# A change to a kernel

A Trainium2 kernel in raw Bass. Each change is traced through the code before it is run; then its result is given, and at the end why.

## The inputs

From the reference program:

~~~python
D_MODEL = 1024
BATCH = 1
SEQ = 256
DEPTH = 4
N_MIXERS = 3
N_MLA_LAYERS = (DEPTH + 2) // 3
N_SWA_LAYERS = (DEPTH + 1) // 3
N_FOX_LAYERS = DEPTH // 3
BLOCK = 128
NEG_INF = -1e30
RMS_EPS = 1e-6
LN_EPS = 1e-5
DEEPNORM_ALPHA = (2 * DEPTH) ** 0.25
DEEPNORM_BETA = (8 * DEPTH) ** -0.25
MLA_HEADS = 16
MLA_NOPE_DIM = 64
MLA_ROPE_DIM = 32
MLA_V_DIM = 64
MLA_Q_RANK = 384
MLA_KV_RANK = 256
ROPE_THETA = 10000.0
MLA_WIDTH = MLA_HEADS * MLA_V_DIM
MLA_IN = MLA_Q_RANK + MLA_KV_RANK + MLA_ROPE_DIM + MLA_WIDTH
SWA_Q_HEADS = 16
SWA_KV_HEADS = 4
SWA_GROUP = SWA_Q_HEADS // SWA_KV_HEADS
SWA_HEAD_DIM = 64
WINDOW = 128
SWA_WIDTH = SWA_Q_HEADS * SWA_HEAD_DIM
SWA_KV_WIDTH = SWA_KV_HEADS * SWA_HEAD_DIM
SWA_IN = 2 * SWA_WIDTH + 2 * SWA_KV_WIDTH
FOX_HEADS = 16
FOX_HEAD_DIM = 64
FOX_WIDTH = FOX_HEADS * FOX_HEAD_DIM
FOX_IN = 4 * FOX_WIDTH + FOX_HEADS
DEPTH_2 = 1
POOL_WINDOWS = (2, 4, 8, 16)
POOL_GROUPS = len(POOL_WINDOWS)
POOL_WIDTH = D_MODEL // 2
EPS = 1e-6
def setup_inputs(seed=0):
    out = dict(first_inputs(seed))
    for name, value in second_inputs(seed + 1).items():
        if name != "x":
            out[name + "_2"] = value
    return out
def setup_inputs(seed=0):
    import zlib
    import numpy as np
    out = dict(_drawn_inputs(seed))
    spreads = {}
    factors = {'mla_q_norm': 8.0,
     'mla_kv_norm': 8.0,
     'swa_sinks': 8.0,
     'b_ada_2': 4.449,
     'norm_mix_g_2': 8.0,
     'pool_scale_2': 3.227,
     'norm_ffn_g_2': 23.878,
     'norm_final_g_2': 7.813}
    for name, (base, spread) in spreads.items():
        noise = np.random.default_rng([zlib.crc32(name.encode()), seed]).standard_normal(out[name].shape)
        drawn = base * np.exp(spread * noise) if base else spread * noise
        out[name] = jnp.asarray(drawn.astype(out[name].dtype))
    for name, factor in factors.items():
        out[name] = (out[name] * factor).astype(out[name].dtype)
    return out
~~~

## The kernel

This version passes the check below. Parts that the changes do not touch are left out, as marked.

~~~python
import concourse.bass as bass
import numpy as np
from concourse import mybir
from contextlib import ExitStack
F32 = mybir.dt.float32
F32R = mybir.dt.float32r
U32 = mybir.dt.uint32
BF16 = mybir.dt.bfloat16
ALU = mybir.AluOpType
ACT = mybir.ActivationFunctionType
AX = mybir.AxisListType
P = 128
S = 256
B = S // P
D = 1024
KD = D // P
DEPTH = 4
ALPHA = float((2 * DEPTH) ** 0.25)
# ... lines 19 to 21 left out
HEADS = 16
HD = 64
Q_RANK, KV_RANK, ROPE = 384, 256, 32
MLA_DK = HD + ROPE
MLA_IN = Q_RANK + KV_RANK + ROPE + D
LATENT = Q_RANK + KV_RANK
MLA_GATE = LATENT + ROPE
# ... lines 29 to 31 left out
MOBA_HEADS = 8
AW = MOBA_HEADS * HD
# ... lines 34 to 37 left out
GT = 4
NKEYS = 128
TOPK = 16
HK = PEER_HEADS * TOPK
COLS = 512
CK = 4
CHUNK = CK * COLS
PIECE = CHUNK // 2
PACE = 15
PK = CK // 2
RAW = 2
# ... lines 49 to 54 stand in the diff
KEPT = [("ident", P), ("iota", NKEYS), ("zeros", P)]
TABLES = KEPT + [("causal", 384), ("dist", 384), ("ones", S),
                 ("mcos", 32), ("msin", 32), ("bcos", 16), ("bsin", 16), ("headrow", HEADS)]
KEPT_W = sum(n for _, n in KEPT)
TABLE_W = sum(n for _, n in TABLES)
# ... lines 60 to 63 left out
def tables():
# ... lines 65 to 73 left out
    parts = {
        "ident": np.eye(P), "causal": np.concatenate([own, zero, own], 1),
        "dist": np.concatenate([i - j - own, i - j + WINDOW - prev, i - j - own], 1),
        "iota": np.broadcast_to(j, (P, P)), "ones": np.ones((P, S)),
# ... lines 78 to 88 left out
def pool_bands():
    out = np.zeros((PG, S, S), np.float32)
    for g, w in enumerate(POOL_WINDOWS):
        for t in range(S):
            lo = max(t + 1 - w, 0)
            out[g, lo:t + 1, t] = np.float32(1.0) / np.float32(min(t + 1, w))
            out[g, t, t] -= 1.0
    return np.ascontiguousarray(out.reshape(PG, B, P, S).transpose(2, 1, 0, 3)).reshape(P, B * PG * S)
class Unit:
    def __init__(self, plan, kind, dst, how, ktiles=KD, cols=COLS, pieces=0, k0=0, col0=0, tiles=4, width=P, pair=None):
        self.kind, self.dst, self.how = kind, dst, how
# ... lines 100 to 102 left out
        self.pair = self.n % PAIRS if pair is None else pair
        same = [u for u in plan if u.pair == self.pair]
        self.before = same[-1] if same else None
        last = plan[-1].count if plan else {"act": 0, "dve": 0}
        self.count = dict(last)
        self.pieces_done = (plan[-1].pieces_done if plan else 0) + pieces
        self.fulls = (plan[-1].fulls if plan else 0) + (pieces == 0)
        self.part_count = []
        for engine, _ in how:
# ... lines 112 to 121 left out
def build(nc, x_in, stream, table_in, bands_in, ln_in, mla_norm_in, sinks_in, wf_in, bf_in, c_in, bada_in, g2_in,
          pool_w_in, pool_scale_in, aug_in, keys_in, x_spill, mod_rows, out):
    n_chunks = stream.shape[0]
    with ExitStack() as ctx:
        def sb(name, shape, dt=F32):
            return ctx.enter_context(nc.sbuf_tensor(name, shape, dt))
        def sem(name):
            return ctx.enter_context(nc.semaphore(name))
# ... lines 130 to 134 left out
        arena = sb("arena", [P, ARENA])
# ... lines 136 to 152 left out
        banks = ctx.enter_context(nc.psum_tensor("banks", [P, 8, COLS], F32))
# ... lines 154 to 174 left out
        mla = dict(h=cut(0, B, MLA_IN), q=cut(3392, B, HEADS * MLA_DK), kv=cut(6464, B, HEADS * 2 * HD),
                   k=cut(10560, B, HEADS * MLA_DK), qT=cut(13632, HEADS, S), kT=cut(17728, HEADS, S),
                   o=cut(10560, B, D), tmp=cut(27200, 4, HEADS, 16), g=cut(28224, LATENT))
        attn = dict(qT=cut(0, KD, S), kT=cut(2048, KD, S), v=cut(4096, B, D), gate=cut(6144, B, D),
# ... lines 179 to 182 left out
        moba = dict(mod=cut(0, 6, D), h=cut(6144, B, D), u=cut(8192, B, AW), q=cut(9216, B, AW), k=cut(10240, B, AW),
# ... lines 184 to 231 left out
        layers = []
        for l in range(DEPTH):
            kind = ("mla", "swa", "fox")[l % 3]
            L = dict(kind=kind, l=l)
            L["xT"] = split_turn_units(KD)
            if kind == "mla":
                L["w_in"] = token_units(mla["h"], MLA_IN)
                L["cT"] = split_turn_units(5)
                L["q_up"] = token_units(mla["q"], HEADS * MLA_DK, ktiles=3, pieces=2)
                L["kv_up"] = [Unit(plan, "token", [heads_of(b, c, c + COLS // P) for b in range(B)], HEADS2, pieces=1, ktiles=2, k0=3)
                              for c in range(0, HEADS, COLS // P)]
                L["kT"] = turn_units(mla["kT"], HEADS, MLA_DK)
                L["qT"] = turn_units(mla["qT"], HEADS, MLA_DK)
                L["late"] = L["qT"][2:]
                L["oT"] = split_turn_units(KD)
            elif kind == "swa":
                L["q"] = feature_units(attn["qT"], KD, [("act", "scaled"), ("dve", "scaled")])
                L["kv"] = [Unit(plan, "mixed", [attn["kT"][:, 0:2], attn["v"][:, :, 0:256]], COPY2, pieces=4)]
                L["gate"] = token_units(attn["gate"], D, SILU2)
                L["late"] = L["gate"]
                L["oT"] = split_turn_units(KD)
            else:
                L["q"] = feature_units(attn["qT"], KD)
                L["f"] = [Unit(plan, "own", [forget[:, 0]], [("dve", "add_bias")])]
                L["k"] = feature_units(attn["kT"], KD)
                L["v"] = token_units(attn["v"], D)
                L["gate"] = token_units(attn["gate"], D, SILU2)
                L["late"] = L["gate"]
                L["oT"] = split_turn_units(KD)
            L["chunks"] = (plan[-1].pieces_done - (layers[-1]["out"][-1].pieces_done if layers else 0)) // 2
# ... lines 262 to 264 left out
            L["ada"] = ada_units()
            layers.append(L)
        M = dict(kind="moba", l=DEPTH)
        M["hT"] = split_turn_units(KD)
        M["u"] = token_units(moba["u"], AW)
        M["q"] = token_units(moba["q"], AW)
        M["k"] = token_units(moba["k"], AW)
        M["v"] = token_units(moba["v"], AW)
        def pool_mix():
            return [Unit(plan, "own", [(0, 2), (2, 4)], [("both", "pool_scale")] * 2)]
        def gate_units(lo, hi):
            return [Unit(plan, "token", [moba["gates"][:, b, c:c + COLS] for b in range(B)], SIGM2, pieces=4) for c in range(lo, hi, COLS)]
        M["gates"] = gate_units(0, 2 * COLS)
        M["qT"] = turn_units(moba["qT"], 4)
        M["kT"] = turn_units(moba["kT"], 4)
        M["diffT"] = [Unit(plan, "own", [moba["diffT"][:, 0:2], moba["diffT"][:, 2:4]], COPY2)]
        M["gates"] += gate_units(2 * COLS, 4 * COLS)
        M["mixT"] = pool_mix()
        M["pool"] = [Unit(plan, "token", [moba["m"][:, b, c * COLS:(c + 1) * COLS] for b in range(B)], [("dve", "gate_pool")] * 2,
                          ktiles=4, pieces=2, col0=c) for c in range(2)]
        M["oT"] = split_turn_units(4, t_at=4)
        M["attn"] = [Unit(plan, "token", [moba["m"][:, b, c * COLS:(c + 1) * COLS] for b in range(B)], [("dve", "gate_attn")] * 2,
# ... lines 287 to 295 left out
        kept_loaded = sem("kept_loaded")
        x_loaded, tables_loaded, ln_loaded, norm_loaded = sem("x_loaded"), sem("tables_loaded"), sem("ln_loaded"), sem("norm_loaded")
        spilled, keys_loaded, end_loaded = sem("spilled"), sem("keys_loaded"), sem("end_loaded")
        piece_hi, piece_lo, hidden_hi, hidden_lo = sem("piece_hi"), sem("piece_lo"), sem("hidden_hi"), sem("hidden_lo")
        fox_loaded, moba_loaded, g2_loaded = sem("fox_loaded"), sem("moba_loaded"), sem("g2_loaded")
        piece_landed = [sem(f"piece_landed{s}") for s in range(RAW * CK // PK)]
        piece_used, unit_full = sem("piece_used"), sem("unit_full")
        evac_act, evac_dve = sem("evac_act"), sem("evac_dve")
        x_ready, x_half, h_half = sem("x_ready"), sem("x_half"), sem("h_half")
        ln_used = sem("ln_used")
        dve_order, act_order = sem("dve_order"), sem("act_order")
        var_ready, dev_ready = sem("var_ready"), sem("dev_ready")
        squares_ready, latent_ready, gate_silu = sem("squares_ready"), sem("latent_ready"), sem("gate_silu")
        q_roped, k_roped, k_built = sem("q_roped"), sem("k_roped"), sem("k_built")
# ... lines 310 to 316 stand in the diff
        bada_loaded, sum_cleared, ada_used = sem("bada_loaded"), sem("sum_cleared"), sem("ada_used")
        ada_summed = sem("ada_summed")
        c_silu, h_ready, merged_ready = sem("c_silu"), sem("h_ready"), sem("merged_ready")
        eps_ready = sem("eps_ready")
        shifted_ready, exp_ready, pick_ready = sem("shifted_ready"), sem("exp_ready"), sem("pick_ready")
        a_taken = sem("a_taken")
        wf_split = sem("wf_split")
        key_matched = sem("key_matched")
        hot_ready, g_full, g_taken = sem("hot_ready"), sem("g_full"), sem("g_taken")
        rms_ready, stored = sem("rms_ready"), sem("stored")
        evac_sem = {"act": evac_act, "dve": evac_dve}
        def wait_full(eng, unit):
            if unit.pieces:
                eng.wait_ge(piece_used, unit.pieces_done)
            else:
                eng.wait_ge(unit_full, unit.fulls)
        def wait_put(eng, units):
            for e in ("act", "dve"):
                counts = [part[e] for u in units for part in u.part_count if e in part]
                if counts:
                    eng.wait_ge(evac_sem[e], max(counts))
# ... lines 338 to 340 left out
        ADA_CHUNKS = ADA_UNITS * KD // CK
        ADA_LANDED = 16 * DEPTH * ADA_CHUNKS // RAW
        n_pieces = 2 * (n_chunks - DEPTH * ADA_CHUNKS)
        FIRST_U = n_pieces - 2 * NKEYS
        FIRST_V = n_pieces - NKEYS
        HALF = NKEYS // 2
        @block.sync
        def _(sp):
# ... lines 349 to 351 left out
            for L in layers:
# ... lines 353 to 372 left out
            with sp.Fori(at // RAW, n_chunks // RAW) as turn:
                for s in range(RAW):
                    for half in range(2):
                        sp.wait_ge(piece_lo, 2 * RAW * turn - 2 * RAW + 2 * s + half + 1 - 2 * DEPTH * ADA_CHUNKS)
# ... lines 377 to 381 left out
            sp.wait_ge(stored, 16 * B)
        @block.gpsimd
        def _(pool):
            def load(dst, src, signal):
                pool.dma_start(dst, src).then_inc(signal, 16)
# ... lines 387 to 392 stand in the diff
                x1, x2 = q[:, :, HD:HD + 16], q[:, :, HD + 16:]
                cos, sin = (const(name)[:, 16 * b:16 * b + 16].unsqueeze(1).broadcast_to([P, HEADS, 16]) for name in ("mcos", "msin"))
                tmp = [mla["tmp"][:, t] for t in range(4)]
                if turned[0]:
                    pool.wait_ge(queries_turned, turned[0])
                pool.tensor_tensor(tmp[0], x1, cos, ALU.mult)
                pool.tensor_tensor(tmp[1], x2, sin, ALU.mult)
                pool.tensor_tensor(tmp[2], x2, cos, ALU.mult)
                pool.tensor_tensor(tmp[3], x1, sin, ALU.mult).then_inc(queries_turned, 1)
# ... lines 402 to 407 left out
            load(mla["g"], rows(mla_norm_in[0]), norm_loaded)
# ... lines 409 to 412 left out
            for l in range(DEPTH):
# ... lines 414 to 420 left out
                if layers[l]["kind"] == "fox":
# ... lines 422 to 429 left out
                    own = const("causal")[:, 0:P].unsqueeze(1).broadcast_to([P, HEADS, P])
                    for part in (0, 2):
                        pool.tensor_tensor(forget_mask[:, :, part], forget_mask[:, :, part], own, ALU.add).then_inc(f_masked, 1)
                if layers[l]["kind"] == "mla":
                    pool.wait_ge(tables_loaded, 16)
                    pool.wait_ge(k_roped, l // 3 + 1)
                    wait_put(pool, layers[l]["q_up"])
# ... lines 437 to 444 stand in the diff
                    load(moba["ps"], pool_scale_in, moba_loaded)
                for i in range(ADA_UNITS):
                    n = ADA_UNITS * l + i
                    wait_put(pool, [layers[l]["ada"][i // 2]])
                    pool.dma_start(mod_rows[:, n * COLS:(n + 1) * COLS], ada_sum[i][0:1]).then_inc(mod_stored, 16)
                if l < DEPTH - 1:
                    pool.wait_ge(ln_used, l + 1)
                    load(ln_gb.rearrange("p a n -> p (a n)"), rows(ln_in[l + 1]), ln_loaded)
                if l == DEPTH - 2:
                    load(mla["g"], rows(mla_norm_in[1]), norm_loaded)
            pool.wait_ge(ln_used, DEPTH)
            load(moba["bands"].rearrange("p a b n -> p (a b n)"), bands_in, moba_loaded)
            pool.wait_ge(mod_stored, 16 * DEPTH * ADA_UNITS)
            load(moba["mod"][:, 3:6].rearrange("p a n -> p (a n)"), rows(mod_rows[0, 3 * D:]), mod_loaded)
# ... lines 459 to 462 left out
            pool.wait_ge(x_ready, DEPTH + 1)
# ... lines 464 to 470 left out
        def _(pe):
            piece = [0]
            def bank_free(unit):
                if unit.before is not None and unit.pair < PAIRS:
# ... lines 475 to 486 left out
            def project(unit, late=()):
# ... lines 488 to 490 left out
                for _ in range(unit.pieces):
# ... lines 492 to 494 left out
                    for kt in range(min(PK, unit.ktiles - k)):
                        first, last = k == 0, k == unit.ktiles - 1
                        a = unit.k0 + k
                        if unit.kind == "token":
# ... lines 499 to 501 left out
                        elif unit.kind == "feature":
# ... lines 503 to 516 left out
            def turn(unit, src):
                bank_free(unit)
                for t in range(unit.tiles):
                    for b in range(B):
                        c = (unit.col0 + t) * unit.width
                        mm = pe.transpose(bank_of(unit, t // 2)[0:unit.width, (t % 2) * S + b * P:(t % 2) * S + (b + 1) * P],
                                          src[:, b, c:c + unit.width], ident)
# ... lines 524 to 544 left out
            def ada_rows(l):
                pe.wait_ge(ada_summed, ADA_UNITS * (l + 1))
                pe.wait_ge(out_taken, heads_done[0])
# ... lines 548 to 575 left out
            def attention(heads, q, k, v, ada=0, late=(), beside=()):
                g0 = heads_done[0]
                def turn_probs(h):
                    g = g0 + h
                    pe.wait_ge(probs_ready, g + 1)
                    if g >= 1:
                        pe.wait_ge(probsT_ready, g)
                    for c in range(3):
                        mm = pe.transpose(banks[:, 6, c * P:(c + 1) * P], probs[:, g % 2, c * P:(c + 1) * P], ident)
                    mm.then_inc(probsT_full, 1)
                def outputs(h):
                    g = g0 + h
                    pe.wait_ge(probsT_ready, g + 1)
                    if g >= 1:
                        pe.wait_ge(out_taken, g)
                    o = banks[:, 7, 0:2 * HD]
                    pt = probsT[:, g % 2]
                    pe.matmul(o[:, 0:HD], pt[:, 0:P], v(h, 0), start=True, stop=True, skip_group_check=True)
                    pe.matmul(o[:, HD:2 * HD], pt[:, P:2 * P], v(h, 0), start=False, stop=False, skip_group_check=True)
                    pe.matmul(o[:, HD:2 * HD], pt[:, 2 * P:3 * P], v(h, 1), start=False, stop=True,
                              skip_group_check=True).then_inc(out_full, 1)
                for i in range(heads + 2):
                    if ada and i == 0:
                        wait_put(pe, late[:1])
                        ada_chunk(0)
                    if beside and i == 2:
                        wait_put(pe, late)
                    if i != 1 and max(i + 1, 2) < heads:
                        scores(max(i + 1, 2), q, k)
                    if ada and i == 5:
                        wait_put(pe, late)
                    if i % 2 == 1 and 2 <= i // 2 <= ada:
                        ada_chunk(i // 2 - 1)
                    if 1 <= i <= heads:
                        turn_probs(i - 1)
                    if i >= 2:
                        outputs(i - 2)
                    if 0 <= i - 2 < 4 * len(beside):
                        project_half(beside[(i - 2) // 4], (i - 2) % 4)
                heads_done[0] += heads
            pe.wait_ge(x_loaded, 16)
            pe.wait_ge(kept_loaded, 16)
            for L in layers:
# ... lines 619 to 624 left out
                if L["kind"] == "mla":
# ... lines 626 to 628 left out
                    for u in L["cT"]:
                        turn(u, mla["h"])
# ... lines 631 to 634 left out
                    for u, ready in zip(L["kT"], L["kv_up"]):
                        wait_put(pe, [ready])
                        turn(u, mla["k"])
                    pe.wait_ge(q_roped, l // 3 + 1)
                    for u in L["qT"][:2]:
                        turn(u, mla["q"])
                    wait_put(pe, L["kT"] + L["qT"][:1])
                    queries, keys = lambda h: mla["qT"][0:MLA_DK, h], lambda h: mla["kT"][0:MLA_DK, h]
                    first_scores(queries, keys)
                    for u in L["qT"][2:]:
                        turn(u, mla["q"])
                    wait_put(pe, L["qT"][1:2])
                    attention(HEADS, queries, keys, lambda h, b: mla["kv"][:, b, 2 * HD * h + HD:2 * HD * (h + 1)],
                              ada=ADA_CHUNKS, late=L["late"])
                    o = mla["o"]
                elif L["kind"] == "swa":
                    for i, u in enumerate(L["q"] + L["kv"] + L["gate"][:1]):
# ... lines 652 to 655 left out
                    queries = lambda h: attn["qT"][half(h):half(h) + HD, h // 8 * 4 + h % 4]
                    keys = lambda h: attn["kT"][half(h):half(h) + HD, h // 8]
                    first_scores(queries, keys)
                    project(L["gate"][1])
                    attention(HEADS, queries, keys,
                              lambda h, b: attn["v"][:, b, HD * (h // SWA_GROUP):HD * (h // SWA_GROUP + 1)],
                              ada=ADA_CHUNKS, late=L["late"])
                    o = attn["o"]
                else:
# ... lines 665 to 673 left out
                    for u in L["k"] + L["v"] + L["gate"][:1]:
                        project(u)
                    wait_put(pe, L["q"] + L["k"] + L["v"])
                    queries = lambda h: attn["qT"][HD * (h % 2):HD * (h % 2 + 1), h // 2]
                    keys = lambda h: attn["kT"][HD * (h % 2):HD * (h % 2 + 1), h // 2]
                    first_scores(queries, keys)
                    project(L["gate"][1])
                    attention(HEADS, queries, keys, lambda h, b: attn["v"][:, b, HD * h:HD * (h + 1)],
                              ada=ADA_CHUNKS, late=L["late"])
# ... lines 683 to 689 stand in the diff
                    project(u, L["oT"][1:] if i == 0 else ())
                ada_rows(l)
            for c, u in enumerate(M["hT"]):
                pe.wait_ge(h_half, c + 1)
                turn(u, moba["h"])
# ... lines 695 to 698 left out
            for u in M["qT"]:
                turn(u, moba["q"])
            pe.wait_ge(k_built, 3)
            for u in M["kT"]:
                turn(u, moba["k"])
# ... lines 704 to 707 left out
            for g in range(PG):
                for b in range(B):
                    mm = pe.matmul(bank_of(unit, g // 2)[:, (g % 2) * S:(g % 2 + 1) * S], moba["u"][:, b, g * P:(g + 1) * P],
                                   moba["bands"][:, b, g], start=(g % 2 == 0 and b == 0), stop=(b == B - 1), skip_group_check=True)
# ... lines 712 to 714 left out
            queries = lambda h: moba["qT"][HD * (h % 2):HD * (h % 2 + 1), h // 2]
            keys = lambda h: moba["kT"][HD * (h % 2):HD * (h % 2 + 1), h // 2]
# ... lines 717 to 721 left out
            for g in range(PG):
                mm = pe.matmul(bank_of(unit, g // 2)[:, (g % 2) * S:(g % 2 + 1) * S], moba["pw"][:, g], moba["diffT"][:, g],
# ... lines 724 to 726 left out
            attention(MOBA_HEADS, queries, keys, lambda h, b: moba["v"][:, b, HD * h:HD * (h + 1)], late=M["mixT"], beside=M["pool"])
            pe.wait_ge(out_taken, heads_done[0])
            for u in M["oT"]:
                turn(u, moba["o"])
            wait_put(pe, M["oT"])
            for u in M["attn"]:
                project(u)
            pe.wait_ge(merged_ready, 1)
            for u in M["mT"]:
                turn(u, moba["m"])
# ... lines 737 to 756 left out
            def first_table(j, s):
# ... lines 758 to 760 left out
                for k in range(KD):
                    mm = parts_product(banks[:, s, 0:S], [x[:, k] for x in w], [xT_hi[:, k], xT_lo[:, k]], k == 0, k == KD - 1)
                mm.then_inc(piece_used, 1)
            def gates(m, s):
                pe.wait_ge(hot_ready, m + s + 1)
                pe.wait_ge(g_taken, m + s + 1)
                for t in range(GT):
                    for part in range(3):
                        mm = pe.matmul(banks[:, 4 + s % 2, t * HALF:(t + 1) * HALF], hot2[:, s % 2, t // 2, :, t % 2], hot1[:, s % 2, part, t // 2, :, t % 2],
# ... lines 770 to 785 left out
            pe.wait_ge(out_taken, heads_done[0])
# ... lines 787 to 806 left out
        def _(act):
# ... lines 808 to 816 left out
            def split_ahead(pieces):
                while done[0] < pieces + RING:
                    if done[0] >= RING:
                        act.wait_ge(piece_used, done[0] - RING + 1)
                    earlier = sum(done[0] >= L["out"][0].pieces_done - L["out"][0].pieces + RING for L in layers)
                    split_piece(done[0] // RING * RING, done[0] % RING, earlier * ADA_LANDED // DEPTH)
                    done[0] += 1
# ... lines 824 to 827 left out
            def evacuate_only(unit):
                for part, (engine, how) in enumerate(unit.how):
# ... lines 830 to 835 left out
                    if how == "keys_values":
                        src = bank_of(unit, part).rearrange("p (h d) -> p h d", d=2 * HD)
                        act.activation(dst[0], src[:, :, 0:HD], ACT.Copy)
                        act.activation(dst[1], src[:, :, HD:], ACT.Copy).then_inc(evac_act, 1)
                        continue
                    if how == "pool_scale":
                        act.wait_ge(moba_loaded, 48)
                        for t in range(2):
                            ins = act.activation(xT_hi[:, dst[0] + t], bank_of(unit, part)[:, t * S:(t + 1) * S], ACT.Copy,
                                                 scale=moba["ps"][:, dst[0] + t:dst[0] + t + 1])
# ... lines 846 to 848 left out
                    src = bank_of(unit, part)[0:dst.shape[0], 0:n]
                    if len(dst.shape) == 3:
                        src = src.rearrange("p (a n) -> p a n", a=dst.shape[1])
                    if how == "scaled":
                        act.activation(dst, src, ACT.Copy, scale=HD ** -0.5).then_inc(evac_act, 1)
                        continue
                    fn = {"copy": ACT.Copy, "split": ACT.Copy, "silu": ACT.Silu, "sigmoid": ACT.Sigmoid}[how]
                    act.activation(dst, src, fn).then_inc(evac_act, 1)
            heads_done = [0]
            def attention(heads, kind, last_gate=None, mix=None, beside=()):
                g0 = heads_done[0]
                before = beside[0].pieces_done - beside[0].pieces if beside else 0
                for i in range(heads + 1):
                    if i < heads:
                        g = g0 + i
                        act.wait_ge(max_ready, g + 1)
                        if g >= 2:
                            act.wait_ge(probsT_full, g - 1)
                        if g >= 4:
                            act.wait_ge(out_taken, g - 3)
                        if kind == "swa":
                            act.activation(sink_exp[:, g % 4], neg_max[:, g % 4], ACT.Exp, bias=sink[:, i:i + 1])
                        for b, (lo, hi) in enumerate(((0, P), (P, 3 * P))):
                            ins = act.activation(probs[:, g % 2, lo:hi], s_sb[:, g % 2, lo:hi], ACT.Exp,
                                                 bias=neg_max[:, g % 4, b:b + 1], accum_out=row_sum[:, g % 4, b:b + 1])
                        ins.then_inc(probs_ready, 1)
                    if i >= 1:
                        g = g0 + i - 1
                        act.wait_ge(probsT_full, g + 1)
                        if g >= 2:
                            act.wait_ge(out_full, g - 1)
                        act.activation(probsT[:, g % 2], banks[:, 6, 0:384], ACT.Copy).then_inc(probsT_ready, 1)
                    if i == 2 and last_gate is not None:
                        split_ahead(last_gate.pieces_done)
                    if i == 0 and mix is not None:
                        evacuate_only(mix)
                        split_ahead(mix.pieces_done)
                    if beside and i >= 4 and i % 2 == 0:
                        split_ahead(before + i // 2 - 1)
                heads_done[0] += heads
            def deviation(n, scale, eps, src):
                act.wait_ge(var_ready, n)
                act.activation(small[:, 0:B], src, ACT.Sqrt, bias=small[:, eps:eps + 1], scale=scale).then_inc(dev_ready, 1)
# ... lines 892 to 895 left out
            for L in layers:
# ... lines 897 to 900 left out
                if L["kind"] == "mla":
# ... lines 902 to 909 left out
                    act.activation(small[:, 14:16], small[:, 10:12], ACT.Sqrt, bias=small[:, 5:6],
                                   scale=1.0 / KV_RANK).then_inc(squares_ready, 1)
# ... lines 912 to 917 left out
                    ins.then_inc(gate_silu, 1)
# ... lines 919 to 952 left out
            def mean_square(x):
# ... lines 954 to 958 left out
                act.activation(small[:, 0:B], small[:, 8:8 + B], ACT.Sqrt, bias=small[:, 5:6], scale=1.0 / D).then_inc(dev_ready, 1)
            act.wait_ge(x_ready, DEPTH)
# ... lines 961 to 971 left out
            act.wait_ge(x_ready, DEPTH + 1)
# ... lines 973 to 1015 left out
            act.wait_ge(x_ready, DEPTH + 2)
            for b in range(B):
                link(act.activation(y_end[:, b], x_end[:, b], ACT.Square, accum_out=small[:, 8 + b:9 + b]))
            act.activation(small[:, 0:B], small[:, 8:8 + B], ACT.Sqrt, bias=small[:, 5:6], scale=1.0 / D).then_inc(dev_ready, 1)
        @block.vector
        def _(dve):
# ... lines 1022 to 1039 left out
            def split_ahead(pieces):
                while done[0] < pieces + RING:
                    split_next()
            def evacuate(unit):
                split_ahead(unit.pieces_done - 1)
                evacuate_only(unit)
                split_ahead(unit.pieces_done)
            def evacuate_only(unit):
                for part, (engine, how) in enumerate(unit.how):
# ... lines 1049 to 1053 left out
                    if engine == "both":
                        dve.wait_ge(evac_act, unit.part_count[part]["act"])
                        lo, hi = dst
                        if how == "split":
                            ins = dve.tensor_tensor(xT_lo[:, lo:hi], bank[:, 0:(hi - lo) * S].rearrange("p (a n) -> p a n", a=hi - lo),
                                                    xT_hi[:, lo:hi].bitcast(F32), ALU.subtract)
                        else:
                            dve.wait_ge(moba_loaded, 48)
                            for t in range(2):
                                ins = dve.scalar_tensor_tensor(out=xT_lo[:, lo + t], in0=bank[:, t * S:(t + 1) * S],
                                                               scalar=moba["ps"][:, lo + t:lo + t + 1],
                                                               in1=xT_hi[:, lo + t].bitcast(F32), op0=ALU.mult, op1=ALU.subtract)
                        ins.then_inc(evac_dve, 1)
                        continue
                    if how == "keys_values":
                        src = bank.rearrange("p (h d) -> p h d", d=2 * HD)
                        dve.tensor_copy(dst[0], src[:, :, 0:HD])
                        dve.tensor_copy(dst[1], src[:, :, HD:]).then_inc(evac_dve, 1)
                        continue
                    n = int(np.prod(dst.shape[1:]))
                    src = bank[0:dst.shape[0], 0:n]
                    if len(dst.shape) == 3:
                        src = src.rearrange("p (a n) -> p a n", a=dst.shape[1])
                    if how == "copy":
                        ins = dve.tensor_copy(dst, src)
                    elif how == "three_parts":
                        link(dve.tensor_copy(picked[:, 2], src[:, 0]))
                        link(dve.tensor_tensor(g_rest, src[:, 0], picked[:, 2], ALU.subtract))
                        link(dve.tensor_copy(picked[:, 3], g_rest))
                        ins = dve.tensor_tensor(picked[:, 4], g_rest, picked[:, 3], ALU.subtract)
                    elif how == "scaled":
                        ins = dve.tensor_scalar(dst, src, HD ** -0.5, None, ALU.mult)
                    elif how == "residual":
                        ins = dve.scalar_tensor_tensor(out=dst, in0=dst, scalar=ALPHA, in1=src, op0=ALU.mult, op1=ALU.add)
                    elif how == "add_bias":
                        ins = dve.tensor_scalar(dst, src, bf[:, 0:1], None, ALU.add)
                    elif how == "gate_pool":
                        c = unit.col0 * COLS
                        ins = dve.tensor_tensor(dst, src, moba["gates"][:, part, c:c + COLS], ALU.mult)
                    elif how == "gate_attn":
                        dve.wait_ge(evac_dve, unit.part_count[part]["dve"] - 1)
                        c = D + unit.col0 * COLS
                        link(dve.tensor_tensor(gated[:, 0], src, moba["gates"][:, part, c:c + COLS], ALU.mult))
                        ins = dve.tensor_tensor(dst, dst, gated[:, 0], ALU.add)
                    elif how == "gate1":
                        dve.wait_ge(evac_dve, unit.part_count[part]["dve"] - 1)
                        link(dve.tensor_tensor(gated[:, 0], src, moba["mod"][:, 2, unit.col0:unit.col0 + COLS], ALU.mult))
# ... lines 1101 to 1103 left out
            gated = s_sb[:, :, :].rearrange("p a n -> p (a n)")[:, 0:COLS].unsqueeze(1)
            def ada_unit(n):
                dve.wait_ge(ada_used, 2 * n + 2)
                dve.wait_ge(bada_loaded, 16 * ADA_UNITS * (n // ADA_UNITS + 1))
                t = ada_sum[n % ADA_UNITS]
# ... lines 1109 to 1115 stand in the diff
                def scale_mask(h):
                    g = g0 + h
                    dve.wait_ge(scores_full, g + 1)
                    if g >= 2:
                        dve.wait_ge(probs_ready, g - 1)
                    raw_scores = banks[:, 4 + g % 2, 0:384]
                    if kind == "swa":
                        slope = float(2.0 ** (-8.0 * (h + 1) / HEADS))
                        ins = dve.scalar_tensor_tensor(out=s_sb[:, g % 2], in0=const("dist"), scalar=-slope, in1=raw_scores,
                                                       op0=ALU.mult, op1=ALU.add)
                    else:
                        added = forget_mask[:, h].rearrange("p c n -> p (c n)") if kind == "fox" else const("causal")
                        ins = dve.scalar_tensor_tensor(out=s_sb[:, g % 2], in0=raw_scores, scalar=scale, in1=added,
                                                       op0=ALU.mult, op1=ALU.add)
# ... lines 1130 to 1133 left out
                    if kind == "swa":
# ... lines 1135 to 1137 left out
                def normalise(h):
                    g = g0 + h
                    dve.wait_ge(probs_ready, g + 1)
                    r = row_sum[:, g % 4]
                    if kind == "swa":
# ... lines 1143 to 1155 stand in the diff
                for h in range(2):
                    scale_mask(h)
                if between is not None:
                    between()
                for i in range(2, heads + 2):
                    if i < heads:
                        scale_mask(i)
                    if i == 2 and gate_ready is not None:
                        gate_ready()
                    if i == 3 and last_split is not None:
                        last_split()
                    if i >= 2:
                        normalise(i - 2)
                    if ada is not None and i % 4 == 0 and 2 <= i // 4 <= ADA_UNITS + 1:
                        ada_unit(ADA_UNITS * ada + i // 4 - 2)
                    if beside and i >= 5 and i % 2 == 1:
                        split_ahead(before + i // 2 - 1)
                        if i == 7:
                            evacuate_only(beside[0])
                heads_done[0] += heads
            def rotate(x1, x2, cos, sin, tmp, last):
                note(dve.tensor_tensor(tmp[0], x1, cos, ALU.mult))
                note(dve.tensor_tensor(tmp[1], x2, sin, ALU.mult))
                note(dve.tensor_tensor(tmp[2], x2, cos, ALU.mult))
                link(dve.tensor_tensor(tmp[3], x1, sin, ALU.mult))
# ... lines 1181 to 1183 left out
                if last is not None:
# ... lines 1185 to 1190 left out
            def layer_norm(l):
                settle()
                for c, u in enumerate(layers[l]["out"]):
                    split_ahead(u.pieces_done - 1)
# ... lines 1195 to 1204 left out
                for c in range(0, D, COLS):
                    for b in range(B):
                        x = x_tok[:, b, c:c + COLS]
                        note(dve.scalar_tensor_tensor(out=x, in0=x, scalar=mean_var[:, b, 0:1], in1=ln_gb[:, 0, c:c + COLS],
                                                      op0=ALU.subtract, op1=ALU.mult))
                    settle()
                    for b in range(B):
                        x = x_tok[:, b, c:c + COLS]
                        note(dve.scalar_tensor_tensor(out=x, in0=x, scalar=small[:, 2 + b:3 + b], in1=ln_gb[:, 1, c:c + COLS],
                                                      op0=ALU.mult, op1=ALU.add))
# ... lines 1215 to 1218 left out
            def modulate(h, gain, scale, shift):
                link(dve.scalar_tensor_tensor(out=scale, in0=scale, scalar=1.0, in1=gain, op0=ALU.add, op1=ALU.mult))
                inverse_root()
                for c in range(0, D, COLS):
                    for b in range(B):
                        note(dve.scalar_tensor_tensor(out=h[:, b, c:c + COLS], in0=x_tok[:, b, c:c + COLS],
                                                      scalar=small[:, 2 + b:3 + b], in1=scale[:, c:c + COLS], op0=ALU.mult, op1=ALU.mult))
# ... lines 1226 to 1230 left out
                dve.sem_inc(h_ready, 1)
            dve.memset(small[:, 4:5], LN_EPS)
            dve.memset(small[:, 5:6], RMS_EPS).then_inc(eps_ready, 1)
            for L in layers:
                l = L["l"]
# ... lines 1236 to 1243 stand in the diff
                    dve.wait_ge(squares_ready, l // 3 + 1)
                    dve.wait_ge(norm_loaded, 16 * (l // 3 + 1))
                    link(dve.reciprocal(small[:, 12:16], small[:, 12:16]))
                    for b in range(B):
                        for a, (lo, hi) in enumerate(((0, Q_RANK), (Q_RANK, LATENT))):
                            note(dve.scalar_tensor_tensor(out=mla["h"][:, b, lo:hi], in0=mla["h"][:, b, lo:hi],
                                                          scalar=small[:, 12 + 2 * a + b:13 + 2 * a + b],
                                                          in1=mla["g"][:, lo:hi], op0=ALU.mult, op1=ALU.mult))
# ... lines 1252 to 1254 left out
                    for b in range(B):
                        kr = mla["h"][:, b, LATENT:MLA_GATE]
                        rotate(kr[:, 0:16], kr[:, 16:32], const("mcos")[:, 16 * b:16 * b + 16], const("msin")[:, 16 * b:16 * b + 16],
                               [mla["tmp"][:, t, 0] for t in range(4)], None)
# ... lines 1259 to 1263 left out
                    if l == 0:
                        dve.wait_ge(fox_loaded, 48)
                        note(dve.tensor_scalar(neg_sink[:, :], sink[:, :], -1.0, None, ALU.mult))
                        link(dve.tensor_copy(wf_hi[:, :, :], wf[:, :, :]))
                        dve.tensor_tensor(wf_lo[:, :, :], wf[:, :, :], wf_hi[:, :, :].bitcast(F32), ALU.subtract).then_inc(wf_split, 1)
                    for u in L["kT"] + L["qT"][:2]:
                        evacuate(u)
# ... lines 1271 to 1283 stand in the diff
                        evacuate(u)
                    wait_put(dve, L["f"])
                    z, t = forget[:, 0], forget[:, 1]
                    link(dve.tensor_scalar(t, z, -1.0, None, ALU.mult))
                    dve.tensor_tensor(t, t, z, ALU.max).then_inc(f_abs, 1)
                    link(dve.tensor_scalar(z, z, 0.0, None, ALU.min))
                    for u in L["k"]:
                        evacuate(u)
                    dve.wait_ge(f_exp, 1)
                    link(dve.tensor_tensor(z, z, forget[:, 2], ALU.subtract))
                    link(dve.tensor_tensor_scan(t, const("ones")[0:HEADS], z, 0.0, ALU.mult, ALU.add))
# ... lines 1295 to 1302 stand in the diff
                layer_norm(l)
            dve.wait_ge(mod_loaded, 16)
            dve.wait_ge(g2_loaded, 16)
            modulate(moba["h"], gain, moba["mod"][:, 1], moba["mod"][:, 0])
            for u in M["hT"]:
# ... lines 1308 to 1310 left out
            for name, signal in (("q", q_roped), ("k", k_built)):
                wait_put(dve, M[name])
                for b in range(B):
                    xh = moba[name][:, b].rearrange("p (h d) -> p h d", d=HD)
                    cos = const("bcos")[:, 8 * b:8 * b + 8].unsqueeze(1).broadcast_to([P, MOBA_HEADS, 8])
                    sin = const("bsin")[:, 8 * b:8 * b + 8].unsqueeze(1).broadcast_to([P, MOBA_HEADS, 8])
                    rotate(xh[:, :, 0:8], xh[:, :, 8:16], cos, sin, [moba["tmp"][:, t] for t in range(4)],
                           signal if b == B - 1 else None)
            for u in M["gates"][:2] + M["qT"] + M["kT"] + M["diffT"] + M["gates"][2:3]:
                evacuate(u)
            def mix():
# ... lines 1322 to 1328 stand in the diff
            for u in M["oT"]:
                evacuate_only(u)
            split_ahead(M["pool"][1].pieces_done)
            wait_put(dve, M["pool"])
            dve.wait_ge(probs_ready, heads_done[0])
            for u in M["attn"]:
                evacuate(u)
            wait_put(dve, M["attn"])
# ... lines 1337 to 1343 left out
            modulate(peer["h"], gain, moba["mod"][:, 4], moba["mod"][:, 3])
# ... lines 1345 to 1356 left out
            for b in range(B):
# ... lines 1358 to 1385 left out
                link(dve.tensor_tensor(square, halves[:, :, 0].unsqueeze(3).broadcast_to(full),
                                       halves[:, :, 1].unsqueeze(2).broadcast_to(full), ALU.add))
                pace(22)
                for lo in (0, 8):
                    for h in range(PEER_HEADS):
                        note(dve.max(cv[:, b, h, lo:lo + 8], cand[:, h]))
                        pace(3)
                    settle()
                    for h in range(PEER_HEADS):
                        note(dve.max_index(ci[:, b, h, lo:lo + 8], cv[:, b, h, lo:lo + 8], cand[:, h]))
                        pace(3)
                    settle()
                    if lo == 0:
# ... lines 1399 to 1403 left out
                dve.tensor_tensor(peer_exp[:, b], cv[:, b], cv[:, b, :, 0:1].broadcast_to(wide), ALU.subtract).then_inc(shifted_ready, 1)
# ... lines 1405 to 1420 left out
            for b in range(B):
# ... lines 1422 to 1425 left out
                dve.tensor_tensor(peer["pick"][:, b, 2].rearrange("p (h k) -> p h k", k=TOPK), peer_exp[:, b],
                                  small[:, 16 + 8 * b:24 + 8 * b].unsqueeze(2).broadcast_to(wide), ALU.mult).then_inc(pick_ready, 1)
# ... lines 1428 to 1432 left out
            def one_hot(half, m, s):
                picks = [picked[:, side, bass.ds(GT * m + GT * s, GT)].rearrange("p (g t) -> p g t", t=2).unsqueeze(2)
                         for side in range(5)]
                mine, every = [P, GT // 2, HALF, 2], [P, GT // 2, NKEYS, 2]
                if half or s:
                    dve.wait_ge(hot_ready, half * HALF + m + s)
                dve.tensor_tensor(match1, keys_rep[:, half * HALF:(half + 1) * HALF].unsqueeze(1).broadcast_to(mine),
                                  picks[0].broadcast_to(mine), ALU.is_equal).then_inc(key_matched, 1)
# ... lines 1441 to 1445 left out
            def gate_hidden(half, m, s):
                dve.wait_ge(g_full, half * HALF + m + s + 1)
                mine = hidden[:, half * HALF:(half + 1) * HALF, bass.ds(GT * m + GT * s, GT)]
                dve.tensor_tensor(mine, mine, banks[:, 4 + s % 2, 0:GT * HALF].rearrange("p (t n) -> p n t", t=GT),
                                  ALU.mult).then_inc(g_taken, 1)
# ... lines 1451 to 1492 left out
            for b in range(B):
                dve.scalar_tensor_tensor(out=y_end[:, b], in0=x_end[:, b], scalar=small[:, 2 + b:3 + b], in1=final_gain,
                                         op0=ALU.mult, op1=ALU.mult).then_inc(rms_ready, 1)
def lay_out(a):
# ... lines 1497 to 1519 left out
    heads = [8 * (i // 4) + 4 * f + i % 4 for i in range(8) for f in range(2)]
# ... lines 1521 to 1569 left out
~~~

## The check

Each version is built for the chip and then run in the instruction-level simulator with its race detector on. The run must end, and the outputs must be finite and agree with the reference within bounds. A version can fail by a data race, a semaphore race, a deadlock, NaN or inf, wrong values, a read of memory that it has not written, or a refusal by the build. The simulator fills memory that was never written with NaN and refuses most reads of bytes that still belong to an earlier tile. The race detector takes semaphore waits and drains, with what follows from them, as order. Queue order serves between TensorE's matmuls and transposes, except in the row-tile case below; on another engine it does not order a compute instruction's write after an earlier compute instruction's read, whatever the distance. It also counts as data races, when nothing orders them, two engines on one PSUM bank and 32-partition quadrant, reads included; two matmuls from different row tiles of one tiling mode into one bank and quadrant; and two Pool instructions in which different Q7 cores both read or both write the same 16 partitions, the cores being counted from each operand's start partition. A wait on an engine's compute instruction covers its earlier compute instructions. Most reads of SBUF or PSUM bytes last written under another tensor's name are refused, padding included.

## Change 1, to the kernel above

~~~diff
--- before.py
+++ after.py
@@ -49,6 +49,7 @@
 RING = 4
 PAIRS = 2
 ADA_UNITS = 6 * D // COLS // DEPTH
+GATE_GROUPS = ((0, 4), (4, 8), (8, 12), (12, 15), (15, 16))
 ARENA = NKEYS * S
 X_TOK = 22528
 REST = X_TOK + B * D
@@ -310,7 +311,7 @@
         queries_turned = sem("queries_turned")
         scores_full, scores_taken, max_ready = sem("scores_full"), sem("scores_taken"), sem("max_ready")
         probs_ready, probsT_full, probsT_ready = sem("probs_ready"), sem("probsT_full"), sem("probsT_ready")
-        out_full, out_taken = sem("out_full"), sem("out_taken")
+        out_full, out_taken, gated_heads = sem("out_full"), sem("out_taken"), sem("gated_heads")
         f_abs, f_exp, f_ready = sem("f_abs"), sem("f_exp"), sem("f_ready")
         f_stored, f_spread, f_masked = sem("f_stored"), sem("f_spread"), sem("f_masked")
         c_loaded, mod_stored, mod_loaded = sem("c_loaded"), sem("mod_stored"), sem("mod_loaded")
@@ -387,6 +388,18 @@
             def rows(src):
                 return src.partition_broadcast(P)
             load(kept[:, :], table_in[:, 0:KEPT_W], kept_loaded)
+            def gate_heads(l):
+                L = layers[l]
+                if L["kind"] == "mla":
+                    pool.wait_ge(gate_silu, l // 3 + 1)
+                    o, gate = mla["o"], mla["h"][:, :, MLA_GATE:]
+                else:
+                    wait_put(pool, L["gate"])
+                    o, gate = attn["o"], attn["gate"]
+                for lo, hi in GATE_GROUPS:
+                    pool.wait_ge(out_taken, HEADS * l + hi)
+                    mine = o[:, :, lo * HD:hi * HD]
+                    pool.tensor_tensor(mine, mine, gate[:, :, lo * HD:hi * HD], ALU.mult).then_inc(gated_heads, 1)
             turned = [0]
             def rotate_queries(b):
                 q = mla["q"][:, b].rearrange("p (h d) -> p h d", d=MLA_DK)
@@ -437,8 +450,8 @@
                     for b in range(B):
                         rotate_queries(b)
                     pool.sem_inc(q_roped, 1)
+                gate_heads(l)
                 if l == DEPTH - 1:
-                    pool.wait_ge(out_taken, DEPTH * HEADS)
                     load(moba["mod"][:, 0:3].rearrange("p a n -> p (a n)"), rows(mod_rows[0, 0:3 * D]), mod_loaded)
                     load(gain, rows(g2_in[0]), g2_loaded)
                     load(moba["pw"], pool_w_in, moba_loaded)
@@ -683,7 +696,8 @@
                     o = attn["o"]
                 pe.wait_ge(out_taken, heads_done[0])
                 pe.wait_ge(ada_summed, ADA_UNITS * (l + 1))
-                for u in L["oT"]:
+                for u, groups in zip(L["oT"], (2, len(GATE_GROUPS))):
+                    pe.wait_ge(gated_heads, len(GATE_GROUPS) * l + groups)
                     turn(u, o)
                 wait_put(pe, L["oT"][0:1])
                 for i, u in enumerate(L["out"]):
@@ -1109,7 +1123,7 @@
                 bank = layers[n // ADA_UNITS]["ada_banks"][n % ADA_UNITS]
                 dve.scalar_tensor_tensor(out=t, in0=banks[:, bank], scalar=1.0 / 32, in1=t, op0=ALU.mult,
                                          op1=ALU.add).then_inc(ada_summed, 1)
-            def attention(heads, kind, scale, o, gate, ada=None, between=None, gate_ready=None, last_split=None,
+            def attention(heads, kind, scale, o, ada=None, between=None, gate_ready=None, last_split=None,
                           beside=()):
                 g0 = heads_done[0]
                 before = beside[0].pieces_done - beside[0].pieces if beside else 0
@@ -1143,13 +1157,8 @@
                         link(dve.tensor_tensor(r, r, sink_exp[:, g % 4], ALU.add))
                     link(dve.reciprocal(r, r))
                     dve.wait_ge(out_full, g + 1)
-                    for b in range(B):
-                        src = banks[:, 7, b * HD:(b + 1) * HD]
-                        if gate is None:
-                            ins = dve.tensor_scalar(o[:, b, h * HD:(h + 1) * HD], src, r[:, b:b + 1], None, ALU.mult)
-                        else:
-                            ins = dve.scalar_tensor_tensor(out=o[:, b, h * HD:(h + 1) * HD], in0=src, scalar=r[:, b:b + 1],
-                                                           in1=gate[:, b, h * HD:(h + 1) * HD], op0=ALU.mult, op1=ALU.mult)
+                    ins = dve.tensor_tensor(o[:, :, h * HD:(h + 1) * HD], banks[:, 7, 0:B * HD].rearrange("p (b d) -> p b d", b=B),
+                                            r.unsqueeze(2).broadcast_to([P, B, HD]), ALU.mult)
                     ins.then_inc(out_taken, 1)
                 if kind == "fox":
                     dve.wait_ge(f_masked, 2)
@@ -1236,8 +1245,6 @@
                 for u in L["xT"]:
                     evacuate_only(u)
                 split_ahead(L["xT"][-1].pieces_done)
-                def gates_landed():
-                    wait_put(dve, L["gate"])
                 if L["kind"] == "mla":
                     for u in L["w_in"][0:2]:
                         evacuate(u)
@@ -1271,13 +1278,12 @@
                     def queries_left():
                         for u in L["qT"][2:]:
                             evacuate(u)
-                    attention(HEADS, "mla", float(MLA_DK ** -0.5), mla["o"], mla["h"][:, :, MLA_GATE:], l, queries_left,
-                              lambda: dve.wait_ge(gate_silu, l // 3 + 1))
+                    attention(HEADS, "mla", float(MLA_DK ** -0.5), mla["o"], l, queries_left)
                 elif L["kind"] == "swa":
                     for u in L["q"] + L["kv"] + L["gate"][:1]:
                         evacuate(u)
-                    attention(HEADS, "swa", HD ** -0.5, attn["o"], attn["gate"], l,
-                              lambda: split_ahead(L["gate"][1].pieces_done - 1), gates_landed,
+                    attention(HEADS, "swa", HD ** -0.5, attn["o"], l,
+                              lambda: split_ahead(L["gate"][1].pieces_done - 1), None,
                               lambda: split_ahead(L["gate"][1].pieces_done))
                 else:
                     for u in L["q"] + L["f"]:
@@ -1295,8 +1301,8 @@
                     dve.tensor_scalar(z, t, -1.0, None, ALU.mult).then_inc(f_ready, 1)
                     for u in L["v"] + L["gate"][:1]:
                         evacuate(u)
-                    attention(HEADS, "fox", HD ** -0.5, attn["o"], attn["gate"], l,
-                              lambda: split_ahead(L["gate"][1].pieces_done - 1), gates_landed,
+                    attention(HEADS, "fox", HD ** -0.5, attn["o"], l,
+                              lambda: split_ahead(L["gate"][1].pieces_done - 1), None,
                               lambda: split_ahead(L["gate"][1].pieces_done))
                 for u in L["oT"]:
                     evacuate(u)
@@ -1322,7 +1328,7 @@
                 split_ahead(M["gates"][3].pieces_done - 1)
                 evacuate_only(M["mixT"][0])
                 split_ahead(M["mixT"][0].pieces_done)
-            attention(MOBA_HEADS, "moba", HD ** -0.5, moba["o"], None, between=mix,
+            attention(MOBA_HEADS, "moba", HD ** -0.5, moba["o"], between=mix,
                       gate_ready=lambda: wait_put(dve, M["gates"]), beside=M["pool"])
             split_ahead(M["pool"][1].pieces_done - 1)
             evacuate_only(M["pool"][1])
~~~

### Trace

1. Hunks in order.
- `GATE_GROUPS`: five head ranges, (0,4) (4,8) (8,12) (12,15) (15,16).
- New semaphore `gated_heads`.
- New Pool helper `gate_heads(l)`: waits `gate_silu` or the gate puts, then `out_taken`; multiplies `o` in place by `gate` in SBUF, incrementing `gated_heads`.
- Pool layer loop: calls `gate_heads(l)` and drops `pool.wait_ge(out_taken, DEPTH * HEADS)` before the loads of the last layer.
- PE: waits on `gated_heads` before each `oT` turn.
- DVE `attention`: parameter `gate` goes.
- DVE `normalise`: one `tensor_tensor` from bank 7 times `r` instead of two gated operations.
- `gates_landed` goes; three layer calls and the moba call lose `gate`, and the MLA call loses its `gate_silu` wait.

2. Counts. At l=0 the groups wait for `out_taken` 4, 8, 12, 15, 16. At l=1 they wait for 20 to 32, and at l=3 for 52, 56, 60, 63, 64. DVE increments once per head, so 16 per layer. `gated_heads` ends layers at 5, 10, 15, 20. PE waits 2 and 5 at l=0, and 17 and 20 at l=3. Unit `oT[0]` of four tiles of width 128 covers columns 0 to 511, which are heads 0 to 7, the first two groups. `oT[1]` covers heads 8 to 15, all five. The counts agree.

3. Is the new DVE operand legal? `banks[:, 7, 0:B * HD]` is [P,128], viewed as [P,2,64]. `r` is [P,2], then [P,2,1] broadcast to [P,2,64]. The output `o[:, :, h*64:(h+1)*64]` is [P,2,64]. Only one tensor input is in PSUM, which is what the Trainium skill's PSUM page permits to VectorE. `link(dve.reciprocal(r, r))` precedes the read as it did before. ACT's reuse of `row_sum[:, g % 4]` waits `out_taken` at `g - 3`, and the single instruction carries that increment. This closes. The arguments also match: `l, queries_left` land on `ada` and `between`.

4. Pool operands. `o` and `gate` are both cuts of the SBUF arena, so the Pool's lack of PSUM access does not matter. Each operand starts at partition 0, so each core works on its own 16 partitions. The groups use disjoint columns. Pool reads `o` after DVE's `out_taken` and the gate after `gate_silu` or `wait_put(pool, L["gate"])`. This closes.

5. Could Pool's new block close a cycle? Attention of layer l needs from Pool the rotated queries (`q_roped`), the forget masks (`f_masked`) and the bias loads. The first two are issued above `gate_heads(l)`. What follows is `wait_put(pool, [layers[l]["ada"][i // 2]])`, whose units PE makes in `ada_rows(l)`, after `oT` and `out`. Pool already stood there past the end of the heads. Lines 414 to 420 are left out, but they too are above the call. No cycle shows.

6. Do the removed DVE waits leave a later DVE write loose? At l=0, `mla["h"]` is reused by the next layer's `attn["qT"]` at offset 0. Pool waits `gate_silu`, then increments `gated_heads` to 5; PE waits for that before `turn(u, o)` of `oT[1]`; DVE evacuates that unit after its full signal. ACT's silu and Pool's reads are therefore before those writes. The same chain covers `attn["gate"]` in layers 1 and 2. This closes for PE, ACT and DVE.

7. That chain passes through PE. What of writes issued by Pool itself? In the last layer the order is now:
`gate_heads(l)`, `if l == DEPTH - 1:`, `load(moba["mod"][:, 0:3].rearrange(...), rows(mod_rows[0, 0:3 * D]), mod_loaded)`.
Layer 3 has kind `("mla", "swa", "fox")[0]`, so the gate is `mla["h"][:, :, MLA_GATE:]`. `mla["h"]` is `cut(0, B, MLA_IN)` with `MLA_IN` = 384+256+32+1024 = 1696, so it occupies elements 0 to 3391. `MLA_GATE` is 672. The gate occupies 672 to 1695 for b=0 and 2368 to 3391 for b=1.
`moba["mod"]` is `cut(0, 6, D)`, so `[:, 0:3]` is elements 0 to 3071. The DMA writes all the gate of b=0 and 2368 to 3071 of b=1.

8. Is anything between the last gate read and that DMA? The last group, (15,16), reads gate columns 960 to 1023, which is 1632 to 1695 for b=0, inside the DMA's range. It increments `gated_heads` to 20. `load` is only `pool.dma_start(dst, src).then_inc(signal, 16)`, without a wait. The diff prints `gate_heads(l)`, the `if` and the first load as neighbours. Nothing on Pool waits for `gated_heads`.

9. Could the earlier wait serve? The wait for `out_taken` 64 is inside `gate_heads`, before the multiply of group (15,16), so it shows DVE's completion and not the multiply's. Before the change DVE read the gate, and `out_taken` at 64 did cover all those reads. The reader has moved to Pool and the order did not follow.

10. Could queue order serve? The check says queue order serves between TensorE's matmuls and transposes, except in the row-tile case, and does not order a compute instruction's write after an earlier compute instruction's read on another engine. The Trainium skill's GPSIMD Engine Reference says a core goes on to the next Pool instruction when its own share is done, while others may still be working, and that completion gates only what waits on the semaphore. The DMA also lands through the DMA engines. So the read of the gate and the DMA's write are unordered. Even groups (8,12) and (12,15) have no Pool completion wait.

11. Remaining places. The `gain`, `pw` and `ps` targets stand on lines left out or elsewhere, so they add nothing here. The `ada_sum` stores and `ln_gb` load do not touch the gate. The load of `mla["g"]` at l=2 goes to 28224 onward, away from `o` and `gate`. The load of `bands` waits `ln_used` at 4, which follows PE's wait for `gated_heads` 20.

12. Weighing: counts, shapes and cross-engine chains hold. One fault remains, in layer 3: Pool's multiply reads arena 672 to 1695 and 2368 to 3391, and the unwaited Pool DMA writes 0 to 3071. No printed line orders them. The forecast is a data race reported at that load.

Verdict before the run: it fails with a data race (chance of passing: 6 in 100).

### Result

The version failed with a data race.

~~~text
RaceCondition: Single-core race (core 0)
WRITE(arena) without proper synchronization with prior op READ(arena) which is Pool instruction #95, but this WRITE is only synchronized with Pool instructions through #94. The current op is SDMA packets on SWDGE queue 0 (qPoolDynamic) engines 0,1,2,3,4,5,6,7,8,9,10,11,12,13,14,15 (#36 on engine 0).
Prior Instruction I-636 :  PL TensorTensor wait:S[out_taken]>=52 out=[dt.float32@arena_set+10560:[[32768, 128], [1024, 2], [1, 256]]] in=[dt.float32@arena_set+10560:[[32768, 128], [1024, 2], [1, 256]], dt.float32@arena_set+672:[[32768, 128], [1696, 2], [1, 256]]] op=AluOpType.mult  update:S[gated_heads]++1
Current Instruction I-645 :  PL DMACopy out=[dt.float32@arena_set:[[32768, 128], [1, 3072]]] in=[dt.float32@mod_rows_set:[[0, 128], [1, 3072]]] queue=qPoolDynamic mode=Copy oob_is_err=True cce_op=AluOpType.bypass single_packet=False ant_dge_precooked=False  update:S[mod_loaded]+=16
~~~

## Trying a fix

Steps 7 to 10 found it. Prior I-636, waiting `out_taken` 52 = 48 + 4, is layer 3's group (0,4), reading arena from 672; current I-645 writes 0 to 3071. Pool order is known only through #94, and I-636 is #95. The load needs completion of all gate multiplies: `gated_heads` 20.

~~~diff
--- before.py
+++ after.py
@@ -453,4 +453,5 @@
                 gate_heads(l)
                 if l == DEPTH - 1:
+                    pool.wait_ge(gated_heads, len(GATE_GROUPS) * DEPTH)
                     load(moba["mod"][:, 0:3].rearrange("p a n -> p (a n)"), rows(mod_rows[0, 0:3 * D]), mod_loaded)
                     load(gain, rows(g2_in[0]), g2_loaded)
~~~

Five increments in each of four layers give 20, and the last comes from group (15,16), so the wait covers every gate read before the DMA. The five multiplies stand above the wait and need only `out_taken` and `gate_silu`, so no cycle arises. The later loads of that block are covered too. The risk left is a second race, hidden by this one, in the moba part or on a left-out line; the printed chains through PE look closed. Chance of passing: 87 in 100.

The patched version passed the check.

The run confirms that the added wait removes the race and that no other fault remains for the check, though the patched version was not run on a chip. It cures the fault: `gated_heads` at 20 is Pool's own completion of the reads. It gives up only the overlap of the last multiplies with the start of that load and of the Pool work queued behind it, in layer 3 alone. The change's aim is kept whole.

## Why change 1 failed

The deciding rule, as the message shows it: on an engine other than TensorE, queue order does not order the write of a DMA that the engine issues after an earlier compute instruction's read. The Trainium skill's GPSIMD Engine Reference agrees that completion gates only what waits on the semaphore. Before the change DVE read the gate, and `pool.wait_ge(out_taken, DEPTH * HEADS)` covered those reads.

The trace in hindsight. Steps 7 to 10 decided it, and they hold: the overlap, the missing Pool wait, and `out_taken` counting DVE's work only. Step 8 argued from group (15,16) and step 10 extended the fault to earlier groups; the message names (0,4), the same fault. Step 2's tiling of `oT` rests on `split_turn_units`, whose body is left out, and step 5 leaned on what lines 414 to 420 hold. Step 11 concluded that the `gain`, `pw` and `ps` loads add nothing because their targets are not printed, which does not follow: these loads also lost the order behind the gate reads that `out_taken` 64 had given, and whether their targets overlap bytes that the multiplies use cannot be told from the printed lines. The patch's wait stands before them as well. The patched version's pass bears out, for the simulator, the counts of step 2, the operands of steps 3 and 4, the absence of a cycle in step 5 and the cross-engine chain of step 6.

To carry over. When a read moves from another engine onto the engine that later issues a DMA over the same bytes, check that the DMA is ordered after that reader's own completion, by a wait on its semaphore, by an explicit drain of that engine, or by a chain of waits that starts from it, as the `bands` load is through PE and `ln_used`. A wait that only shows the former reader's completion no longer covers the read.
